# A change to a kernel

A Trainium2 kernel in raw Bass. Each change is traced through the code before it is run; then its result is given, and at the end why.

## The inputs

From the reference program:

~~~python
D_MODEL = 1024
BATCH = 1
SEQ = 2048
DEPTH = 1
PLE_DIM = 256
RWKV_HEADS = 8
RWKV_HEAD_DIM = 64
RWKV_WIDTH = RWKV_HEADS * RWKV_HEAD_DIM
DECAY_LORA = 64
AAA_LORA = 64
MV_LORA = 32
GATE_LORA = 128
LNX_EPS = 64e-5
SWA_Q_HEADS = 8
SWA_KV_HEADS = 2
SWA_HEAD_DIM = 64
SWA_GROUP = SWA_Q_HEADS // SWA_KV_HEADS
SWA_WIDTH = SWA_Q_HEADS * SWA_HEAD_DIM
SWA_KV_WIDTH = SWA_KV_HEADS * SWA_HEAD_DIM
WINDOW = 128
BLOCK = 128
ATTN_SCALE = 1.0 / math.sqrt(SWA_HEAD_DIM)
REL_BUCKETS = 32
REL_MAX_DIST = 128
MIX_WIDTH = RWKV_WIDTH + SWA_WIDTH
D_FF = 4 * D_MODEL
NORM_EPS = 1e-6
RWKV_COLS = 3 * RWKV_WIDTH + DECAY_LORA + AAA_LORA + GATE_LORA
SWA_COLS = SWA_WIDTH + 2 * SWA_KV_WIDTH
IN_COLS = RWKV_COLS + SWA_COLS
kernel_name = "hymba_rwkv7_swa_sink_hybrid"
_drawn_inputs = setup_inputs
def setup_inputs(seed: int = 0) -> dict:
    key = jax.random.key(seed)
    ks = iter(jax.random.split(key, 40))
    f32 = jnp.float32
    def nrm(shape, scale):
        return jax.random.normal(next(ks), shape, f32) * scale
    def gain(shape):
        return 1.0 + nrm(shape, 0.05)
    L, Lm1 = DEPTH, DEPTH - 1
    return {
        "x": nrm((BATCH, SEQ, D_MODEL), 1.0),
        "p": nrm((DEPTH, BATCH, SEQ, PLE_DIM), 1.0),
        "norm_mix_g": gain((L, D_MODEL)),
        "w_in": nrm((L, D_MODEL, IN_COLS), D_MODEL ** -0.5),
        "mu_shift": jax.random.uniform(next(ks), (L, RWKV_COLS), f32),
        "w0": jax.random.uniform(next(ks), (L, RWKV_WIDTH), f32, -5.0, 0.0),
        "w_up": nrm((L, DECAY_LORA, RWKV_WIDTH), 0.1),
        "a0": nrm((L, RWKV_WIDTH), 0.1),
        "a_up": nrm((L, AAA_LORA, RWKV_WIDTH), 0.5 * AAA_LORA ** -0.5),
        "g_up": nrm((L, GATE_LORA, RWKV_WIDTH), GATE_LORA ** -0.5),
        "vres_down": nrm((Lm1, D_MODEL, MV_LORA), D_MODEL ** -0.5),
        "mu_vres": jax.random.uniform(next(ks), (Lm1, MV_LORA), f32),
        "v0": 1.0 + nrm((Lm1, RWKV_WIDTH), 0.1),
        "vres_up": nrm((Lm1, MV_LORA, RWKV_WIDTH), 0.5 * MV_LORA ** -0.5),
        "k_k": 0.85 + nrm((L, RWKV_WIDTH), 0.05),
        "k_a": 1.0 + nrm((L, RWKV_WIDTH), 0.05),
        "r_k": nrm((L, RWKV_HEADS, RWKV_HEAD_DIM), 0.1),
        "lnx_g": gain((L, RWKV_WIDTH)),
        "lnx_b": nrm((L, RWKV_WIDTH), 0.01),
        "sinks": nrm((L, SWA_Q_HEADS), 1.0),
        "rel_bias": nrm((REL_BUCKETS, SWA_Q_HEADS), 0.5),
        "w_out": nrm((L, MIX_WIDTH, D_MODEL), MIX_WIDTH ** -0.5),
        "norm_mlp_g": gain((L, D_MODEL)),
        "w_ff_up": nrm((L, D_MODEL, D_FF), D_MODEL ** -0.5),
        "w_ff_down": nrm((L, D_FF, D_MODEL), D_FF ** -0.5),
        "ple_proj": nrm((L, PLE_DIM, D_MODEL), PLE_DIM ** -0.5),
        "ple_norm_g": gain((L, D_MODEL)),
        "ple_gate": nrm((L, D_MODEL, D_MODEL), D_MODEL ** -0.5),
        "final_norm_g": gain((D_MODEL,)),
    }
def setup_inputs(seed=0):
    import zlib
    import numpy as np
    out = dict(_drawn_inputs(seed))
    spreads = {}
    factors = {'w_up': 3.183,
     'a0': 3.799,
     'k_k': 14.715,
     'k_a': 2.73,
     'lnx_g': 3.455,
     'lnx_b': 30.276,
     'sinks': 8.0,
     'ple_norm_g': 3.36,
     'rel_bias': 3.228}
    for name, (base, spread) in spreads.items():
        noise = np.random.default_rng([zlib.crc32(name.encode()), seed]).standard_normal(out[name].shape)
        drawn = base * np.exp(spread * noise) if base else spread * noise
        out[name] = __import__('jax').numpy.asarray(drawn.astype(out[name].dtype))
    for name, factor in factors.items():
        out[name] = (out[name] * factor).astype(out[name].dtype)
    return out
~~~

## The kernel

This version passes the check below. Parts that the changes do not touch are left out, as marked.

~~~python
from contextlib import ExitStack
import numpy as np
import concourse.bass as bass
from concourse import mybir
F32 = mybir.dt.float32
F32R = mybir.dt.float32r
ALU = mybir.AluOpType
ACT = mybir.ActivationFunctionType
AX = mybir.AxisListType
P = 128
SEQ, D, PLE, FF = 2048, 1024, 256, 4096
DK = D // P
TILES = SEQ // P
HEADS, HD = 8, 64
RW = HEADS * HD
PAIRS = RW // P
# ... lines 17 to 29 left out
SUB = 32
LEVELS = 5
SEEN = P // SUB + 1
KEYS = SEEN * SUB
# ... lines 34 to 96 left out
NORM_DVE = [f"{s}{j}" for j in range(TPB) for s in ("inv", "xn")] + upto("lo", DK)
NORM_ACT = [f"{s}{j}" for j in range(TPB) for s in ("ss", "rms")] + upto("hi", DK)
PROJ_PE = upto("z", ZT)
PROJ_ACT = upto("copy", ZT)
PROJ_DVE = [f"{s}{f}" for f in range(RWT) for s in ("first", "diff", "zs", "keep")]
MIX_PE = (["lora", "gate", "norm", "beta", "alpha", "kappa"] + upto("score", 4) + ["bonus", "av", "att0", "mz0", "mz1", "att1",
           "mz2", "mz3", "mz4", "q", "b", "pv", "uw",
           "sa0", "grow0", "sa1", "grow1", "y", "out"])
MIX_ACT = ["tanh", "sig_g", "kk_sq", "sw", "av", "p_inc", "p_inv", "p_exc", "gate", "beta_t", "avt",
           "exp0", "esink0", "exp1", "esink1", "att", "y_rms"]
logits_of = lambda n: [f"{s}{n}" for s in ("logit", "max", "top", "neg", "gap")]
probs_of = lambda n: [f"{s}{n}" for s in ("den", "inv", "probs", "pt")]
level_of = lambda l: [f"{s}{l}" for s in ("z", "up", "m")]
MIX_DVE = (["kk_raw", "cum", "ascale", "kk_max", "kk_inv", "cumx", "kmod", "kka", "v_t", "alpha", "beta", "rk", "kappa", "ends", "rho", "alpha_t", "kappa_t"]
# ... lines 111 to 117 stand in the diff
        out += step(g, "up") + (tail if g == HG - 1 else []) + step(g, "down")
    return out
FIN_PE = (each("out", 2, 4) + upto("turn", DK)
          + per_group(lambda g, s: [f"up{g}_{i}" for i in range(8)] if s == "up" else [f"down{g}_{n}_{j}" for n in range(2) for j in range(4)],
                      ["pt"])
          + each("ple", 2, 4) + upto("xt", DK) + each("gate", 2, 4))
FIN_PE.insert(FIN_PE.index("up0_0") + 1, "inv_row")
for _turned, _last in (("turn0", "out1_3"), ("xt0", "ple1_3")):
    FIN_PE.remove(_turned)
    FIN_PE.insert(FIN_PE.index(_last), _turned)
FIN_ACT = (upto("ss0_", 4) + upto("ss1_", 3) + upto("hi", 4) + ["ss1_3"] + [f"hi{k}" for k in range(4, DK)] + ["rms", "inv_row"]
           + per_group(lambda g, s: [f"{s}{g}_{i}" for i in range(8) for s in ("square", "exact")] if s == "up" else [], upto("p_hi", 2))
           + each("e_copy", 2, 4)[:-1] + ["x2_hi0", "e_copy1_3"] + [f"x2_hi{k}" for k in range(1, DK)] + [f"{s}{j}" for s in ("ess", "erms") for j in range(4)]
           + each("sig", 2, 4))
FIN_DVE = (each("out_add", 2, 4) + upto("lo", 4) + ["ss"] + [f"lo{k}" for k in range(4, DK)] + ["inv"]
           + per_group(lambda g, s: [f"{s}{g}_{i}" for i in range(8) for s in ("relu", "h_lo")] if s == "up"
                       else [f"down_add{g}_{n}_{j}" for n in range(2) for j in range(4)], upto("p_lo", 2))
           + upto("x2_lo", DK) + [f"{s}{j}" for j in range(4) for s in ("einv", "e_norm")]
           + [f"{s}{n}_{j}" for n in range(2) for j in range(4) for s in ("gmul", "x_add")])
END_ACT = upto("sum0_", 4) + ["sum1_0", "rms0"] + [f"{s}{j - (s == 'left')}" for j in range(1, 4) for s in ("sum1_", "rms", "left")] + ["left3"]
END_DVE = upto("gained", 4) + ["rest"] + [f"{s}{j}" for j in range(4) for s in ("inv", "right")]
# ... lines 139 to 152 stand in the diff
    for i, place in enumerate(places):
        while given < place:
            next(fill)
            given += 1
        next(tiles[i // MIX_STEPS])
    for t in tiles:
        assert next(t, None) is None
    for _ in fill:
        pass
def one_after_another(*parts):
    for p in parts:
        yield from p
def whole_program(norm, proj, mix, fin):
    for part in (norm(0), proj(0)):
        for _ in part:
            pass
    side_by_side(one_after_another(proj(1), proj(2), proj(3)), [mix(t) for t in range(TPB)], BESIDE_PROJ)
    for b in range(1, BLOCKS):
        side_by_side(fin(b - 1), [mix(t) for t in range(b * TPB, (b + 1) * TPB)], BESIDE_FIN)
# ... lines 172 to 178 left out
def finish_layer(nc, x, p, mixT, out, params, consts, ple_g, final_g, w_out, w_up, w_down, w_ple, w_gate, first_block):
# ... lines 180 to 182 left out
    with ExitStack() as ctx:
        sb = lambda n, s, d=F32: ctx.enter_context(nc.sbuf_tensor(n, s, d))
        sem = lambda n: ctx.enter_context(nc.semaphore(n))
        ps = ctx.enter_context(nc.psum_tensor("ps", [P, 8, 512], F32))
# ... lines 187 to 207 left out
        v_raw, v_win = sb("v_raw", [P, P // SUB, KEYS]), sb("v_win", [P, SEEN, P])
# ... lines 209 to 215 left out
        pt = work[:, KK:T1 + 1, :].rearrange("p w t -> p (w t)")[:, 4 * KEYS:12 * KEYS].rearrange("p (kv j t) -> p kv j t", kv=2, j=PAIRS)
# ... lines 217 to 225 left out
        ysum, yvar = sb("ysum", [P, HEADS]), sb("yvar", [P, HEADS])
        xx = work[:, SW, :].rearrange("p (o q t) -> p o q t", o=2, q=HEADS)
        avt, xt64 = work[:, CUM, :], work[:, PINV, :].rearrange("p (q t) -> p q t", q=HEADS)
        wT = four(KK)
        sa, y, ysq = work[:, AV, :], work[:, KM, :], work[:, T1, :]
        attT = pp[:, 0, :, :]
        col = lambda n: par[:, PV[n][0]:PV[n][1]]
        cst = lambda n: con[:, CC[n][0]:CC[n][1]]
        ident = cst("ident")
        gain_of = (col("norm_mix_g"), col("norm_mlp_g"))
        over = lambda a, n: a.unsqueeze(2).broadcast_to([a.shape[0], a.shape[1], n])
        tok64 = lambda c: slice(c * CH, (c + 1) * CH)
        held64 = lambda c, a: tok64(c ^ a)
        four_tiles = [(f, a, c) for f in range(PAIRS) for a, c in ((0, 0), (1, 1), (1, 0), (0, 1))]
# ... lines 240 to 245 stand in the diff
        up_bank = lambda g, i: (i + 3) % 4 if g == 0 else i % 4
        last_up = lambda g, bank: 4 + (bank + 1) % 4 if g == 0 else 4 + bank
        ext, oneh = att_mem[0:HEADS, 0:EXT], att_mem[0:BUCKETS + 1, EXT:2 * EXT]
        relb = att_mem[0:BUCKETS + 1, 2 * EXT:2 * EXT + HEADS]
        par_in, con_in, ext_in, mix_in_c, gain_in = sem("par_in"), sem("con_in"), sem("ext_in"), sem("mix_consts_in"), sem("gain_in")
        ident_in, relb_one, ext_ps, ext_sb, row_st, skew_st, bias_in, set_up = (
            sem("ident_in"), sem("relb_one"), sem("ext_ps"), sem("ext_sb"), sem("row_st"), sem("skew_st"), sem("bias_in"), sem("set_up"))
        raw_in = [*raw_in_pair, sem("raw_in2"), sem("raw_in3")]
        w_hi_done, w_lo_done, w_used = sem("w_hi_done"), sem("w_lo_done"), sem("w_used")
        x_tile_in = [sem(f"x_tile_in{j}") for j in range(TPB)]
        z_stored = [sem("z_stored0"), sem("z_stored1")]
        v_in = sem("v_in")
        rw_in, qkv_in, rw_stored, att_stored = sem("rw_in"), sem("qkv_in"), sem("rw_stored"), sem("att_stored")
        x_in, p_in, h_in, out_stored = sem("x_in"), sem("p_in"), first_in, sem("out_stored")
        norm_pe, norm_act, norm_dve = Marks(sem("norm_pe"), NORM_PE), Marks(sem("norm_act"), NORM_ACT), Marks(sem("norm_dve"), NORM_DVE)
        proj_pe, proj_act, proj_dve = Marks(sem("proj_pe"), PROJ_PE), Marks(sem("proj_act"), PROJ_ACT), Marks(sem("proj_dve"), PROJ_DVE)
        mix_pe, mix_act, mix_dve = (Marks(sem("mix_pe"), MIX_PE), Marks(sem("mix_act"), MIX_ACT),
                                              Marks(sem("mix_dve"), MIX_DVE))
# ... lines 264 to 291 left out
        with nc.Block() as block:
            @block.sync
            def _(sp):
# ... lines 295 to 312 left out
                def load_qkv(t):
# ... lines 314 to 320 left out
                    for i in range(P // SUB):
                        m0 = 0 if t else P // SUB - i
                        cols = slice(t * P + (i + m0) * SUB, t * P + (i + SEEN) * SUB)
                        sp.dma_start(v_raw[sub32(i), :, m0 * SUB:], zT[ZT - 1, :, cols].rearrange("(b d) t -> d b t", d=SUB)).then_inc(qkv_in, 16)
# ... lines 325 to 328 left out
                def load_v(t):
                    stored_z(t)
                    for i in range(P // SUB):
                        cols = slice(PADC + t * P + i * SUB, PADC + t * P + (i + 1) * SUB)
                        sp.dma_start(kappa_t[sub32(i), :].rearrange("d (b t) -> d b t", t=SUB),
# ... lines 334 to 356 left out
                        yield
                        if b < BLOCKS - 1 and f in (10, 12, 14, 16):
                            yield
                    if b == 0:
                        sp.wait_ge(set_up, 7)
                        load_qkv(0)
                        load_rw(0)
                        load_v(0)
                def mix(t):
                    for step in range(MIX_STEPS):
                        if step == 13 and t < TILES - 1:
                            sp.wait_ge(*mix_pe.done(t, "att1"))
                            load_qkv(t + 1)
                        if step == 9 and t < TILES - 1:
# ... lines 371 to 383 stand in the diff
                def fin(b):
                    at = 0
                    def chunk():
                        nonlocal at
                        load_weights(fin_chunk(b, at) + 3)
                        at += 1
                    for i in range(8):
                        chunk()
                        yield
                        if i == 0:
                            if b:
                                sp.wait_ge(*fin_dve.done(b - 1, "x_add1_3"))
                            else:
                                sp.wait_ge(*norm_dve.done(BLOCKS - 1, "xn3"))
# ... lines 398 to 450 left out
            def _(pe):
                T = nc.tensor
# ... lines 453 to 459 left out
                def norm_round(b, r):
# ... lines 461 to 465 left out
                    for k in (2 * r, 2 * r + 1):
                        for j in range(TPB):
                            mm = T.transpose(ps[:, norm_bank(b, k), j * P:(j + 1) * P], e[:, j, k * P:(k + 1) * P], ident)
                    mm.then_inc(norm_pe.mark(f"turn{r}"), 1)
                def norm(b):
                    pe.wait_ge(ident_in, 16)
                    for j in range(TPB):
                        pe.wait_ge(*norm_dve.done(b, f"xn{j}"))
                        for k in range(DK):
                            mm = T.transpose(ps[:, norm_bank(b, k), j * P:(j + 1) * P], e[:, j, k * P:(k + 1) * P], ident)
# ... lines 476 to 478 left out
                def proj(b):
                    hi, lo = hT[b % 2]
                    for f in range(ZT):
# ... lines 482 to 486 left out
                        if b == 0 and f == 1:
                            pe.wait_ge(ext_in, 32)
                            pe.wait_ge(relb_one, 1)
                            T.matmul(ps[0:HEADS, M0, 0:EXT], relb, oneh, start=True, stop=True).then_inc(ext_ps, 1)
                        dst = ps[:, f % 2, :]
                        for k in range(DK):
# ... lines 493 to 495 left out
                            mm = T.matmul(dst, wh, hi[:, k, :], start=(k == 0), stop=False)
                            if k == 0:
                                mm.then_inc(w_used, 1)
                            T.matmul(dst, wh, lo[:, k, :], start=False, stop=False)
                            mm = T.matmul(dst, wl, hi[:, k, :], start=False, stop=(k == DK - 1))
# ... lines 501 to 505 left out
                            norm_round(b + 1, f // 2 - 5)
                            yield
                def mix(t):
                    after = lambda marks, step: pe.wait_ge(*marks.done(t, step))
                    pair = lambda h: (h % 2, h // 2)
                    quad = lambda f, a: a * PAIRS + f
                    def scores(r):
                        for j in (2 * r, 2 * r + 1):
                            for i in range(P // SUB):
                                for kv in range(2):
                                    rows = half64(kv)
                                    mm = T.matmul(ps[sub32(i), M1 + kv, (j % 2) * KEYS:(j % 2 + 1) * KEYS], qT[rows, j, sub32(i)],
                                                  kT[rows, i * SUB:i * SUB + KEYS], start=True, stop=True)
                        mm.then_inc(mix_pe.mark(f"att{r}"), 1)
                    def probs_by_values():
# ... lines 521 to 527 stand in the diff
                        for f in range(PAIRS):
                            mm = T.transpose(ps[:, bank, f * P:(f + 1) * P], src[:, f, :], ident)
                        mm.then_inc(mix_pe.mark(name), 1)
                    if t:
                        pe.wait_ge(*mix_dve.done(t - 1, "rw"))
                    else:
                        pe.wait_ge(ext_sb, 1)
                    yield
                    after(mix_act, "sig_g")
                    for f in range(PAIRS):
                        T.matmul(ps[:, M3, f * P:(f + 1) * P], lora[0:HD, f * P:(f + 1) * P], zs[0:HD, 12, :], start=True, stop=True)
                        mm = T.matmul(ps[:, M0, f * P:(f + 1) * P], lora[HD:P, f * P:(f + 1) * P], zs[HD:P, 12, :], start=True, stop=True)
                    mm.then_inc(mix_pe.mark("lora"), 1)
                    for f in range(PAIRS):
                        mm = T.matmul(ps[:, M1, f * P:(f + 1) * P], gup[:, f * P:(f + 1) * P], zs[:, 13, :], start=True, stop=True)
                    mm.then_inc(mix_pe.mark("gate"), 1)
                    after(mix_act, "kk_sq")
                    for f in range(PAIRS):
                        mm = T.matmul(ps[:, M2, 2 * f:2 * f + 2], four(T1)[:, f, :], ones[:, 0:P:HD], start=True, stop=True)
# ... lines 547 to 551 left out
                    after(mix_act, "gate")
# ... lines 553 to 561 left out
                    after(mix_act, "beta_t")
                    after(mix_dve, "alpha_t")
                    after(mix_dve, "kappa_t")
                    for g in range(2):
                        for f in (2 * g, 2 * g + 1):
                            for src, at in ((four(AV), 0), (four(KM), 2 * CH)):
                                for a in range(2):
                                    for c in range(2):
                                        at_f = (f % 2) * 4 * CH + at
                                        mm = T.matmul(ps[tok64(c), M0 + 2 * g + a, at_f:at_f + 2 * CH], src[half64(a), f, tok64(c)],
                                                      pp[half64(a), :, f, tok64(c)], start=True, stop=True)
# ... lines 573 to 579 left out
                    for n in range(2):
                        for a in range(2):
                            mm = T.matmul(ps[half64(a ^ n), M3 if n else M0, PAIRS * HD:], ones[half64(a), half64(a)],
                                          work[half64(a), KK, n * PAIRS * HD:(n + 1) * PAIRS * HD], start=True, stop=True)
                    mm.then_inc(mix_pe.mark("bonus"), 1)
                    for f, a, c in four_tiles:
                        h = 2 * f + a
                        mm = T.matmul(ps[held64(c, a), M3 if a else M0, f * HD:(f + 1) * HD], bm[tok64(c), h, 2, :],
# ... lines 588 to 592 left out
                    for l in range(LEVELS):
                        after(mix_dve, f"m{l}" if l else "yb")
                        for q in range(HEADS):
                            for i in range(4):
                                mm = T.matmul(ps[sub32(i), M0, (l % 2) * 256 + q * SUB:(l % 2) * 256 + (q + 1) * SUB], ax[sub32(i), q, :],
                                              xx[sub32(i), 1, q, :], start=True, stop=True)
# ... lines 599 to 604 left out
                    for h in range(HEADS):
                        a, f = pair(h)
                        q = quad(f, a)
                        for c in range(2):
                            mm = T.matmul(ps[sub32(2 * c + 1), M0, q * SUB:(q + 1) * SUB], bm[sub32(2 * c), h, 0, SUB:], xx[sub32(2 * c), 0, q, :],
                                          start=True, stop=True)
                    mm.then_inc(mix_pe.mark("q"), 1)
                    yield
                    after(mix_dve, "q")
                    for q in range(HEADS):
                        for c in range(2):
                            mm = T.matmul(ps[sub32(2 * c), M0, 256 + q * SUB:256 + (q + 1) * SUB], ax[sub32(2 * c + 1), q, :], xx[sub32(2 * c + 1), 1, q, :],
                                          start=True, stop=True)
                    mm.then_inc(mix_pe.mark("b"), 1)
                    yield
# ... lines 620 to 628 stand in the diff
                            T.matmul(ps[half64(a), M0 + c, f * CH:(f + 1) * CH], alpha_t[tok64(c), h * HD:(h + 1) * HD],
                                     xt64[tok64(c), quad(f, a), :], start=True, stop=True)
                    for f, a, c in four_tiles:
                        h = 2 * f + a
                        mm = T.matmul(ps[held64(c, a), M2 + a, f * HD:(f + 1) * HD], xt64[tok64(c), quad(f, a), :],
                                      avt[tok64(c), h * HD:(h + 1) * HD], start=(f == 0), stop=False)
                    mm.then_inc(mix_pe.mark("uw"), 1)
                    yield
                    def state_grow(c):
                        for h in range(HEADS):
                            a, f = pair(h)
                            dst = ps[half64(a), M0 + c, f * HD:(f + 1) * HD]
                            mm = T.matmul(dst, beta_t[tok64(c), h * HD:(h + 1) * HD], sa[tok64(c), h * HD:(h + 1) * HD],
                                          start=False, stop=(f == PAIRS - 1))
                        mm.then_inc(mix_pe.mark(f"grow{c}"), 1)
                    after(mix_dve, "wT")
                    pe.wait_ge(set_up, 7)
                    if t:
                        pe.wait_ge(*mix_dve.done(t - 1, "state1"))
                    for h in range(HEADS):
                        a, f = pair(h)
                        mm = T.matmul(ps[held64(0, a), M2 + a, f * HD:(f + 1) * HD], wT[half64(a), f, tok64(0)], state[half64(a), 0, f, :],
                                      start=False, stop=(f == PAIRS - 1))
                    mm.then_inc(mix_pe.mark("sa0"), 1)
                    for h in range(HEADS):
                        a, f = pair(h)
                        for c in range(2):
                            T.matmul(ps[half64(a), M0 + c, f * HD:(f + 1) * HD], kappa_t[tok64(c), h * HD:(h + 1) * HD],
                                     v_t[tok64(c), h * HD:(h + 1) * HD], start=(f == 0), stop=False)
                    yield
                    after(mix_dve, "sa0")
                    state_grow(0)
                    yield
# ... lines 662 to 667 stand in the diff
                                 start=False, stop=(f == PAIRS - 1))
                    for f in range(PAIRS):
                        for a, c in ((0, 0), (1, 1), (0, 1), (1, 0)):
                            mm = into_y(f, a, c, pp[half64(a), 1, f, tok64(c)], state[half64(a), c, f, :], f == 0, False)
                    mm.then_inc(mix_pe.mark("sa1"), 1)
                    yield
                    after(mix_dve, "sa1")
                    state_grow(1)
                    pe.wait_ge(*mix_pe.done(t, "sa1"))
                    for rows_of, src in ((3, v_t), (1, sa)):
                        for f, a, c in four_tiles:
                            h = 2 * f + a
                            mm = into_y(f, a, c, bm[tok64(c), h, rows_of, :], src[tok64(c), h * HD:(h + 1) * HD], False, rows_of == 1 and f == PAIRS - 1)
                    mm.then_inc(mix_pe.mark("y"), 1)
# ... lines 682 to 685 left out
                    for f in range(PAIRS):
                        mm = T.transpose(ps[:, M0, f * P:(f + 1) * P], y[:, f * P:(f + 1) * P], ident)
# ... lines 688 to 690 left out
                def fin(b):
# ... lines 692 to 697 left out
                    def by_tokens(s, hi, lo, k0, j, first, final, name, opens):
                        for k in range(2):
                            ah, al = (a[:, k0 + k, j * P:(j + 1) * P] for a in (hi, lo))
                            wh, wl = (w[:, s, k * 512:(k + 1) * 512] for w in (w_hi, w_lo))
                            mm = T.matmul(ps[:, j, :], ah, wh, start=(first and k == 0), stop=False)
                            if opens and k == 0:
                                mm.then_inc(w_used, 1)
                            T.matmul(ps[:, j, :], ah, wl, start=False, stop=False)
                            mm = T.matmul(ps[:, j, :], al, wh, start=False, stop=(final and k == 1))
                        if final:
                            mm.then_inc(fin_pe.mark(name), 1)
                    def turn(name, low, k):
                        if k >= 4:
                            done(fin_dve, f"{low}{(0, 1, 2, 4)[k - 4]}")
                        for j in range(4):
                            mm = T.transpose(ps[:, turn_bank(k), j * P:(j + 1) * P], xr[:, j, k * P:(k + 1) * P], ident)
# ... lines 714 to 734 left out
                    def up_half(s, g, i, half):
                        bank = up_bank(g, i)
                        for k in range(4 * half, 4 * half + 4):
# ... lines 738 to 740 left out
                            mm = T.matmul(ps[:, bank, :], wh, act_hi[:, k, :], start=(k == 0), stop=False)
                            if k == 0:
                                mm.then_inc(w_used, 1)
                            T.matmul(ps[:, bank, :], wh, act_lo[:, k, :], start=False, stop=False)
                            mm = T.matmul(ps[:, bank, :], wl, act_hi[:, k, :], start=False, stop=(k == DK - 1))
# ... lines 746 to 761 left out
                    for g in range(HG):
                        for i in range(8):
# ... lines 764 to 774 left out
                            if g == 0 and i == 0:
                                done(fin_dve, "inv")
                                for j in range(4):
                                    mm = T.transpose(ps[:, 2, j * P:(j + 1) * P], stat[:, 1, j:j + 1].broadcast_to([P, P]), ident)
                                mm.then_inc(fin_pe.mark("inv_row"), 1)
                            yield
                        if g == HG - 1:
# ... lines 782 to 784 left out
                            for k in range(2):
                                for j in range(4):
                                    mm = T.transpose(ps[:, k, j * P:(j + 1) * P], pin[:, j, k * P:(k + 1) * P], ident)
# ... lines 788 to 845 left out
            def _(act):
# ... lines 847 to 883 left out
                def bias_rows(f):
                    if f == 1:
                        act.wait_ge(ext_ps, 1)
                        S.activation(ext, ps[0:HEADS, M0, 0:EXT], ACT.Copy).then_inc(ext_sb, 1)
# ... lines 888 to 893 left out
                    if f == 12:
                        act.wait_ge(skew_st, 16)
                        for i in range(P // SUB):
                            act.dma_start(bias[sub32(i), :, :], bass.AP(skew, P - 1, [[EXT - 1, SUB], [P * EXT, HEADS], [1, KEYS]])).then_inc(bias_in, 16)
# ... lines 898 to 926 left out
                def mix(t):
# ... lines 928 to 931 left out
                    def exps(r):
# ... lines 933 to 935 left out
                        o.then_inc(mix_act.mark(f"exp{r}"), 1)
                        S.activation(esink[:, :], gap[:, :], ACT.Exp).then_inc(mix_act.mark(f"esink{r}"), 1)
                    def copy(step, dst, src, made):
                        after(mix_pe, made)
                        S.activation(dst, src, ACT.Copy).then_inc(mix_act.mark(step), 1)
                    for step in range(MIX_STEPS):
                        if step == 0:
                            act.wait_ge(rw_in, 16 * (t + 1))
                            S.activation(zs[0:HD, 12, :], zs[0:HD, 12, :], ACT.Tanh).then_inc(mix_act.mark("tanh"), 1)
                            S.activation(zs[:, 13, :], zs[:, 13, :], ACT.Sigmoid).then_inc(mix_act.mark("sig_g"), 1)
                            after(mix_dve, "kk_raw")
                            S.activation(work[:, T1, :], work[:, KK, :], ACT.Square).then_inc(mix_act.mark("kk_sq"), 1)
                        if step == 1:
                            after(mix_pe, "lora")
                            for name, dst, bank, base in (("sw", SW, M3, "w0"), ("av", AV, M0, "a0")):
                                for f in range(PAIRS):
                                    o = S.activation(four(dst)[:, f, :], ps[:, bank, f * P:(f + 1) * P], ACT.Sigmoid, bias=col(base)[:, f:f + 1])
                                o.then_inc(mix_act.mark(name), 1)
                        if step == 3:
                            after(mix_dve, "cum")
                            S.activation(pp[:, 1, :, :], four(CUM), ACT.Exp, scale=-DECAY).then_inc(mix_act.mark("p_inc"), 1)
                            S.activation(four(PINV), four(CUM), ACT.Exp, scale=DECAY).then_inc(mix_act.mark("p_inv"), 1)
                            after(mix_dve, "cumx")
                            if t:
                                act.wait_ge(att_stored, 16 * t)
                            S.activation(pp[:, 0, :, :], four(SW), ACT.Exp, scale=-DECAY).then_inc(mix_act.mark("p_exc"), 1)
                            if t:
                                act.wait_ge(*mix_dve.done(t - 1, "rw_gate"))
                            copy("gate", gate[:, :, :], ps[:, M1, :].rearrange("p (f t) -> p f t", f=PAIRS), "gate")
                        if step == 5:
                            copy("beta_t", beta_t[:, :], ps[:, M1, :], "beta")
                        if step == 8:
                            after(mix_pe, "av")
                            of_head = avt.rearrange("p (f a v) -> p a f v", a=2, v=HD)
                            S.activation(of_head[:, 0], ps[:, M0, 0:PAIRS * HD].rearrange("p (f v) -> p f v", f=PAIRS), ACT.Copy)
                            for c in range(2):
                                o = S.activation(of_head[tok64(c), 1], ps[held64(c, 1), M3, 0:PAIRS * HD].rearrange("p (f v) -> p f v", f=PAIRS), ACT.Copy)
                            o.then_inc(mix_act.mark("avt"), 1)
                        if step in (9, 12):
# ... lines 975 to 982 stand in the diff
                def fin(b):
                    done = lambda marks, step: act.wait_ge(*marks.done(b, step))
                    at = 0
                    def chunk(freed=None):
                        nonlocal at
                        high(fin_chunk(b, at) + 1, freed)
                        at += 1
                    def sums(n, j):
                        done(fin_dve, f"out_add{n}_{j}")
                        if n or j:
                            done(fin_act, f"ss{(4 * n + j - 1) // 4}_{(j - 1) % 4}")
                        S.activation(tmp[:, 0, :], xr[:, j, n * 512:(n + 1) * 512], ACT.Square, accum_out=stat[:, 4 + n, j:j + 1]).then_inc(
                            fin_act.mark(f"ss{n}_{j}"), 1)
                    for i in range(8):
# ... lines 997 to 1135 left out
            def _(dve):
# ... lines 1137 to 1152 left out
                def split_mix(b, c):
                    dve.wait_ge(*h_act.done(b, f"hi{c}"))
                    part = slice(2 * c, 2 * c + 2)
# ... lines 1156 to 1197 left out
                def mix(t):
# ... lines 1199 to 1206 left out
                    def logits(n):
                        after(mix_pe, f"att{n}")
                        for kv in range(2):
                            hs = slice(4 * kv + 2 * n, 4 * kv + 2 * n + 2)
                            o = V.scalar_tensor_tensor(logit[:, 2 * kv:2 * kv + 2, :].rearrange("p h t -> p (h t)"), ps[:, M1 + kv, 0:2 * KEYS], HD ** -0.5,
                                                       bias[:, hs, :].rearrange("p h t -> p (h t)"), ALU.mult, ALU.add)
                        if t == 0:
                            o.then_inc(set_up, 1)
                            dve.wait_ge(set_up, 8 + n)
                            for i in range(P // SUB):
                                before = logit[sub32(i), :, 0:P - i * SUB]
# ... lines 1218 to 1222 left out
                        of_round = sink[:, :].rearrange("p (kv r j) -> p kv r j", kv=2, r=2)[:, :, n, :]
                        two = lambda a: a[:, :].rearrange("p (kv j) -> p kv j", kv=2)
# ... lines 1225 to 1228 left out
                    def probabilities(n):
                        after(mix_act, f"esink{n}")
# ... lines 1231 to 1236 left out
                        V.transpose(pt[:, :, 2 * n:2 * n + 2, :].rearrange("p kv j t -> p kv (j t)"), logit.rearrange("p (kv j) t -> p kv (j t)", kv=2)).then_inc(mix_dve.mark(f"pt{n}"), 1)
                    def chunk_of_sa(c):
                        after(mix_pe, f"sa{c}")
                        for a in range(2):
                            key = over(knorm[tok64(c), :].rearrange("p (f a) -> p a f", a=2)[:, a], HD)
                            o = V.tensor_tensor(sa[tok64(c), :].rearrange("p (f a v) -> p a f v", a=2, v=HD)[:, a],
                                                ps[held64(c, a), M2 + a, 0:PAIRS * HD].rearrange("p (f v) -> p f v", f=PAIRS), key, ALU.mult)
                        o.then_inc(mix_dve.mark(f"sa{c}"), 1)
                    def chunk_of_state(c):
                        after(mix_pe, f"grow{c}")
                        V.tensor_tensor(grow, ps[:, M0 + c, 0:PAIRS * HD].rearrange("p (f v) -> p f v", f=PAIRS), state[:, c, :, :],
                                        ALU.add).then_inc(mix_dve.mark(f"grow{c}"), 1)
                        own(f"grow{c}")
                        V.tensor_tensor(state[:, 1 - c, :, :], grow, ends[:, :, c:c + 1].broadcast_to([P, PAIRS, HD]), ALU.mult).then_inc(
                            mix_dve.mark(f"state{c}"), 1)
# ... lines 1252 to 1254 left out
                    for step in range(MIX_STEPS):
# ... lines 1256 to 1258 left out
                        if step == 2:
                            after(mix_act, "sw")
# ... lines 1261 to 1263 left out
                            after(mix_act, "av")
# ... lines 1265 to 1282 left out
                        if step == 4:
                            after(mix_act, "p_exc")
# ... lines 1285 to 1304 left out
                        if step == 7:
                            for n in range(4):
                                after(mix_pe, f"score{n}")
                                h0 = 4 * (n // 2) + n % 2
                                V.tensor_tensor(bm[:, h0:h0 + 3:2, :, :].rearrange("p h a t -> p h (a t)"),
                                                ps[:, M0 + n, :].rearrange("p (h x) -> p h x", h=2),
                                                cst("score_mask").unsqueeze(1).broadcast_to([P, 2, 4 * CH]), ALU.mult).then_inc(mix_dve.mark(f"mask{n}"), 1)
                        if step == 8:
                            own("mask3")
                            own("kk_inv")
                            for i in range(4):
                                at = (i % 2) * SUB
                                o = V.tensor_tensor(xx[sub32(i), 1, :, :].rearrange("p (a f) t -> p f a t", a=2),
                                                    bm[sub32(i), :, 0, at:at + SUB].rearrange("p (f a) t -> p f a t", a=2),
                                                    over(knorm[sub32(i), :], SUB).rearrange("p (f a) t -> p f a t", a=2), ALU.mult)
                            o.then_inc(mix_dve.mark("init"), 1)
                        if 8 <= step < 8 + LEVELS:
                            l = step - 8
                            if l:
                                after(mix_pe, f"mz{l - 1}")
                                V.tensor_tensor(xx[:, 1, :, :], ps[:, M0, ((l - 1) % 2) * 256:((l - 1) % 2) * 256 + 256].rearrange("p (q t) -> p q t", q=HEADS), xx[:, 1, :, :],
# ... lines 1326 to 1332 left out
                        if step == 8:
                            after(mix_pe, "bonus")
                            after(mix_act, "avt")
                            if t:
                                dve.wait_ge(*mix_dve.done(t - 1, "rw_gate"))
                            bonus = lambda rows, n: ps[rows, M3 if n else M0, PAIRS * HD:].rearrange("p (f t) -> p f t", t=P)
                            V.tensor_tensor(yb[:, 0:2, :], bonus(slice(0, P), 0), v[:, 0:2, :], ALU.mult)
                            for a in range(2):
                                o = V.tensor_tensor(yb[half64(a), 2:4, :], bonus(half64(1 - a), 1), v[half64(a), 2:4, :], ALU.mult)
# ... lines 1342 to 1345 left out
                        if step == 9:
                            dve.wait_ge(qkv_in, 16 * (2 + P // SUB) * (t + 1))
                            if t:
                                dve.wait_ge(*mix_pe.done(t - 1, "pv"))
                            V.transpose(v_win[:, :, :].rearrange("p m (b d) -> p m b d", d=SUB), v_raw[:, :, :].rearrange("p b (m t) -> p m b t", t=SUB)).then_inc(
# ... lines 1351 to 1356 left out
                        if step == 8 + LEVELS:
                            after(mix_pe, f"mz{LEVELS - 1}")
                            V.tensor_tensor(xx[:, 1, :, :], ps[:, M0, 0:256].rearrange("p (q t) -> p q t", q=HEADS), xx[:, 1, :, :],
# ... lines 1360 to 1368 left out
                                            cst("half_sel").rearrange("p (h t) -> p h t", h=2).unsqueeze(1).broadcast_to([P, HEADS, 2, SUB]),
                                            ALU.mult).then_inc(mix_dve.mark("xt64"), 1)
                        if step == 14:
                            after(mix_pe, "q")
                            for c in range(2):
                                rows = sub32(2 * c + 1)
                                o = V.tensor_copy(ax[rows, :, :], ps[rows, M0, 0:256].rearrange("p (q t) -> p q t", q=HEADS))
                            o.then_inc(mix_dve.mark("q"), 1)
                        if step == 14:
                            probabilities(1)
                        if step == 15:
                            after(mix_pe, "b")
                            own("xt64")
                            for c in range(2):
# ... lines 1383 to 1399 stand in the diff
                            V.tensor_scalar(ysum[:, :], ysum[:, :], 1.0 / HD, None, ALU.mult).then_inc(mix_dve.mark("y_mean"), 1)
                            own("y_mean")
                            of_head = lambda rows, a: (ps[rows, M2 + a, PAIRS * HD:].rearrange("p (f v) -> p f v", f=PAIRS),
                                                       over(ysum[rows, :].rearrange("p (f a) -> p a f", a=2)[:, a], HD))
                            y_head = y.rearrange("p (f a v) -> p a f v", a=2, v=HD)
                            V.tensor_tensor(y_head[:, 0], *of_head(slice(0, P), 0), ALU.subtract)
                            for c in range(2):
                                o = V.tensor_tensor(y_head[tok64(c), 1], *of_head(held64(c, 1), 1), ALU.subtract)
                            o.then_inc(mix_dve.mark("y"), 1)
# ... lines 1409 to 1423 stand in the diff
                                o = V.tensor_scalar(rw[:, f, :], ps[:, M0, f * P:(f + 1) * P], ln[:, 0, f:f + 1], ln[:, 1, f:f + 1], ALU.mult, ALU.add)
                            o.then_inc(mix_dve.mark("rw"), 1)
                            own("rw")
                            V.tensor_tensor(rw[:, :, :], rw[:, :, :], yb[:, :, :], ALU.add).then_inc(mix_dve.mark("rw_yb"), 1)
                            own("rw_yb")
                            after(mix_act, "gate")
                            V.tensor_tensor(rw[:, :, :], rw[:, :, :], gate[:, :, :], ALU.mult).then_inc(mix_dve.mark("rw_gate"), 1)
                        yield
                def fin(b):
                    done = lambda marks, step: dve.wait_ge(*marks.done(b, step))
                    half = lambda n: slice(n * 512, (n + 1) * 512)
                    at = 0
                    def chunk():
                        nonlocal at
# ... lines 1438 to 1555 left out
def pack(inputs):
    f = lambda n: np.ascontiguousarray(inputs[n])
    per_feature = lambda a: np.asarray(a).reshape(-1, P).T
# ... lines 1559 to 1605 left out
~~~

## The check

Each version is built for the chip and then run in the instruction-level simulator with its race detector on. The run must end, and the outputs must be finite and agree with the reference within bounds. A version can fail by a data race, a semaphore race, a deadlock, NaN or inf, wrong values, a read of memory that it has not written, or a refusal by the build. The simulator fills memory that was never written with NaN and refuses most reads of bytes that still belong to an earlier tile. The race detector takes semaphore waits and drains, with what follows from them, as order. Queue order serves between TensorE's matmuls and transposes, except in the row-tile case below; on another engine it does not order a compute instruction's write after an earlier compute instruction's read, whatever the distance. It also counts as data races, when nothing orders them, two engines on one PSUM bank and 32-partition quadrant, reads included; two matmuls from different row tiles of one tiling mode into one bank and quadrant; and two Pool instructions in which different Q7 cores both read or both write the same 16 partitions, the cores being counted from each operand's start partition. A wait on an engine's compute instruction covers its earlier compute instructions. Most reads of SBUF or PSUM bytes last written under another tensor's name are refused, padding included.

## Change 1, to the kernel above

~~~diff
--- before.py
+++ after.py
@@ -111,7 +111,7 @@
            + upto("mask", 4) + ["init", "up0", "m0", "yb", "corner"] + logits_of(0) + level_of(1) + ["v_turn"] + level_of(2) + probs_of(0) + level_of(3) + logits_of(1)
            + level_of(4) + [f"z{LEVELS}", "inv_t", "inv", "xt64", "q"] + probs_of(1)
            + ["b", "wT", "sa0", "grow0", "state0", "sa1", "y_sum", "y_mean", "y", "y_sq", "grow1", "state1", "y_var", "y_inv", "y_norm", "rw", "rw_yb", "rw_gate"])
-MIX_STEPS = 26
+MIX_STEPS = 25
 def per_group(step, tail):
     out = []
     for g in range(HG):
@@ -139,14 +139,14 @@
 LAST_ACT = upto("fss", 4) + upto("frms", 4)
 LAST_DVE = [f"{s}{j}" for j in range(4) for s in ("finv", "fout")]
 FIN_CHUNKS = 8 + HG * 16 + 2 + 8
-BESIDE_PROJ = (4, 6, 6, 9, 9, 11, 13, 14, 15, 17, 19, 21, 22, 24, 25, 26, 27, 28, 30, 31, 32, 34, 35, 35, 37, 39, 39, 40, 40, 41, 42,
-               43, 44, 44, 45, 46, 47, 48, 49, 51, 52, 53, 54, 55, 56, 57, 58, 59, 61, 61, 63, 65, 65, 66, 66, 68, 68, 72, 72, 74,
-               75, 77, 78, 79, 80, 81, 82, 83, 84, 84, 85, 85, 86, 87, 88, 88, 90, 91, 91, 92, 92, 93, 95, 97, 97, 98, 99, 101, 103,
-               104, 105, 107, 108, 109, 110, 110, 111, 111, 112, 113, 115, 117, 118, 119)
-BESIDE_FIN = (0, 2, 2, 3, 3, 6, 6, 8, 11, 13, 19, 23, 25, 27, 29, 30, 32, 33, 34, 35, 36, 37, 39, 39, 41, 41, 42, 42, 42, 46, 46,
-               47, 47, 48, 49, 50, 52, 53, 55, 57, 59, 60, 62, 63, 64, 65, 66, 67, 69, 70, 71, 71, 72, 73, 73, 73, 78, 78, 78, 79,
-               80, 82, 84, 85, 87, 89, 91, 93, 95, 96, 97, 98, 100, 101, 104, 104, 105, 105, 106, 106, 106, 110, 110, 111, 112, 112,
-               113, 115, 116, 119, 121, 123, 127, 129, 132, 133, 134, 137, 138, 143, 146, 148, 149, 154)
+BESIDE_PROJ = (4, 6, 6, 9, 9, 11, 13, 14, 15, 17, 19, 21, 22, 24, 25, 26, 27, 30, 31, 32, 34, 35, 35, 37, 39, 39, 40, 40, 41, 42,
+               43, 44, 44, 45, 46, 47, 48, 49, 51, 52, 53, 54, 56, 57, 58, 59, 61, 61, 63, 65, 65, 66, 66, 68, 68, 72, 72, 74,
+               75, 77, 78, 79, 80, 81, 82, 83, 84, 85, 85, 86, 87, 88, 88, 90, 91, 91, 92, 92, 93, 95, 97, 97, 98, 99, 101, 103,
+               104, 105, 107, 108, 109, 110, 111, 111, 112, 113, 115, 117, 118, 119)
+BESIDE_FIN = (0, 2, 2, 3, 3, 6, 6, 8, 11, 13, 19, 23, 25, 27, 29, 30, 32, 34, 35, 36, 37, 39, 39, 41, 41, 42, 42, 42, 46, 46, 47,
+              47, 48, 49, 50, 52, 53, 55, 57, 59, 60, 62, 64, 65, 66, 67, 69, 70, 71, 71, 72, 73, 73, 73, 78, 78, 78, 79, 80, 82,
+              84, 85, 87, 89, 91, 93, 95, 97, 98, 100, 101, 104, 104, 105, 105, 106, 106, 106, 110, 110, 111, 112, 112, 113, 115,
+              116, 119, 121, 123, 127, 129, 132, 134, 137, 138, 143, 146, 148, 149, 154)
 def side_by_side(fill, tiles, places):
     assert len(places) == MIX_STEPS * len(tiles)
     given = 0
@@ -240,6 +240,7 @@
         half64 = lambda a: slice(a * HD, (a + 1) * HD)
         sub32 = lambda i: slice(i * SUB, (i + 1) * SUB)
         M0, M1, M2, M3 = 4, 5, 6, 7
+        AT_PV = slice(3 * P, 4 * P)
         hT = ((h_hi, h_lo), (act_hi, act_lo))
         norm_bank = lambda b, k: 2 + k % 2 if b else k
         turn_bank = lambda k: (0, 1, 2, 3, 0, 1, 2, 0)[k]
@@ -371,13 +372,13 @@
                             sp.wait_ge(*mix_pe.done(t, "gate"))
                             sp.wait_ge(*mix_dve.done(t, "yb"))
                             load_rw(t + 1)
-                        if step == 18:
+                        if step == 17:
                             sp.wait_ge(*mix_act.done(t, "att"))
                             sp.dma_start(mixT[PAIRS:, :, t * P:(t + 1) * P].rearrange("f p t -> p f t"), attT).then_inc(att_stored, 16)
-                        if step == 22 and t < TILES - 1:
+                        if step == 21 and t < TILES - 1:
                             sp.wait_ge(*mix_pe.done(t, "grow1"))
                             load_v(t + 1)
-                        if step == 25:
+                        if step == 24:
                             sp.wait_ge(*mix_dve.done(t, "rw_gate"))
                             sp.dma_start(mixT[0:PAIRS, :, t * P:(t + 1) * P].rearrange("f p t -> p f t"), rw[:, :, :]).then_inc(rw_stored, 16)
                         yield
@@ -521,7 +522,7 @@
                         for m in range(SEEN):
                             for i in range(P // SUB):
                                 for kv in range(2):
-                                    mm = T.matmul(ps[half64(kv), M0 + i, 0:P], v_win[sub32(i), m, half64(kv)],
+                                    mm = T.matmul(ps[half64(kv), M0 + i, AT_PV], v_win[sub32(i), m, half64(kv)],
                                                   pt[sub32(i), kv, :, m * SUB:(m + 1) * SUB], start=(m == 0), stop=(m == SEEN - 1))
                         mm.then_inc(mix_pe.mark("pv"), 1)
                     def tokens_major(name, bank, src):
@@ -620,9 +621,7 @@
                     after(mix_dve, "b")
                     after(mix_dve, "pt1")
                     probs_by_values()
-                    yield
                     after(mix_dve, "xt64")
-                    after(mix_act, "att")
                     for h in range(HEADS):
                         a, f = pair(h)
                         for c in range(2):
@@ -662,6 +661,7 @@
                     def into_y(f, a, c, stationary, moving, start, stop):
                         return T.matmul(ps[held64(c, a), M2 + a, (PAIRS + f) * HD:(PAIRS + f + 1) * HD], stationary, moving, start=start, stop=stop)
                     after(mix_dve, "state0")
+                    after(mix_act, "att")
                     for h in range(HEADS):
                         a, f = pair(h)
                         T.matmul(ps[held64(1, a), M2 + a, f * HD:(f + 1) * HD], wT[half64(a), f, tok64(1)], state[half64(a), 1, f, :],
@@ -975,8 +975,8 @@
                             exps(step // 12)
                         if step == 16:
                             copy("att", attT.rearrange("p j (i t) -> p i j t", i=P // SUB),
-                                 ps[:, M0:M0 + P // SUB, 0:P].rearrange("p i (j t) -> p i j t", j=PAIRS), "pv")
-                        if step == 22:
+                                 ps[:, M0:M0 + P // SUB, AT_PV].rearrange("p i (j t) -> p i j t", j=PAIRS), "pv")
+                        if step == 21:
                             after(mix_dve, "y_var")
                             S.activation(yvar[:, :], yvar[:, :], ACT.Sqrt, scale=1.0 / HD, bias=lnx_eps[:, 0:1]).then_inc(mix_act.mark("y_rms"), 1)
                         yield
@@ -1383,17 +1383,17 @@
                                 rows = sub32(2 * c)
                                 o = V.tensor_copy(xt64[rows, :, SUB:], ps[rows, M0, 256:512].rearrange("p (q t) -> p q t", q=HEADS))
                             o.then_inc(mix_dve.mark("b"), 1)
-                        if step == 17:
+                        if step == 16:
                             after(mix_pe, "uw")
                             V.tensor_copy(wT.rearrange("p f (c t) -> p c f t", c=2),
                                           ps[:, M0:M0 + 2, 0:256].rearrange("p c (f t) -> p c f t", f=PAIRS)).then_inc(mix_dve.mark("wT"), 1)
+                        if step == 17:
+                            chunk_of_sa(0)
                         if step == 18:
-                            chunk_of_sa(0)
+                            chunk_of_state(0)
                         if step == 19:
-                            chunk_of_state(0)
+                            chunk_of_sa(1)
                         if step == 20:
-                            chunk_of_sa(1)
-                        if step == 21:
                             after(mix_pe, "y")
                             V.tensor_reduce(ysum[:, :].rearrange("p (f a) -> p f a", a=2), y_ps, AX.X, ALU.add).then_inc(mix_dve.mark("y_sum"), 1)
                             own("y_sum")
@@ -1409,15 +1409,15 @@
                             own("y")
                             V.tensor_tensor(ysq, y, y, ALU.mult).then_inc(mix_dve.mark("y_sq"), 1)
                             chunk_of_state(1)
-                        if step == 22:
+                        if step == 21:
                             own("y_sq")
                             V.tensor_reduce(yvar[:, :], ysq.rearrange("p (h v) -> p h v", h=HEADS), AX.X, ALU.add).then_inc(mix_dve.mark("y_var"), 1)
-                        if step == 23:
+                        if step == 22:
                             after(mix_act, "y_rms")
                             V.reciprocal(yvar[:, :], yvar[:, :]).then_inc(mix_dve.mark("y_inv"), 1)
                             own("y_inv")
                             V.tensor_tensor(y3, y3, over(yvar[:, :], HD), ALU.mult).then_inc(mix_dve.mark("y_norm"), 1)
-                        if step == 24:
+                        if step == 23:
                             after(mix_pe, "out")
                             dve.wait_ge(rw_stored, 16 * t) if t else None
                             for f in range(PAIRS):
~~~

### Trace

1. The hunks in order.
 - `MIX_STEPS` goes from 26 to 25. This sets the length of the mix generators on each engine.
 - `BESIDE_PROJ` and `BESIDE_FIN` lose entries. They place the steps beside the fill work.
 - `AT_PV = slice(3 * P, 4 * P)` is new, fp32 columns 384:512 of a bank.
 - The sync queue moves its att store from 18 to 17, `load_v` from 22 to 21 and the rw store from 25 to 24.
 - `probs_by_values` writes `ps[half64(kv), M0 + i, AT_PV]` in banks 4 to 7, where it wrote columns 0:128.
 - On PE, the `yield` between pv and uw goes, and `after(mix_act, "att")` goes from before uw.
 - On PE, `after(mix_act, "att")` appears after `after(mix_dve, "state0")`.
 - ACT reads `AT_PV` in its att copy, and `y_rms` moves from step 22 to 21.
 - DVE moves the wT copy from 17 to 16 and everything after it one step earlier.

2. Do the tables still satisfy `assert len(places) == MIX_STEPS * len(tiles)`? With four tiles, 25 * 4 = 100.
 - The rows of `BESIDE_PROJ` hold 30, 28, 28 and 14 entries, which is 100.
 - The rows of `BESIDE_FIN` hold 31, 29, 25 and 15 entries, which is 100.
 - Both rise monotonically and end at 119 and 154, as before. The assertion holds.

3. Does each generator have 25 steps? The sync, ACT and DVE mixes loop over `range(MIX_STEPS)`. PE yields by hand and loses exactly one yield, the one after `probs_by_values()`. Some PE yields stand in left-out lines, but none of those is altered. 26 less one matches 25.

4. DVE step renumbering. `b` stays at 15, wT is now 16, sa0 17, state0 18, sa1 19, the y group 20, y_var 21, y_inv 22 and rw 23. The order of the marks is wT, sa0, grow0, state0, sa1, y_sum and so on, which is the list in `MIX_DVE`. ACT has att at 16 and y_rms at 21, in list order. PE keeps pv, uw, sa0. No mark changes place, so semaphore values still agree.

5. Can the moved waits form a cycle?
 - PE issues pv and then uw, which needs only `xt64` of DVE.
 - ACT att needs pv.
 - DVE wT needs uw.
 - PE later needs `state0`, then att.
 - ACT att needs nothing that PE issues after that wait. ACT's earlier entries, such as `esink1`, precede `pt1`, which PE has already awaited.
 - Sync at 17 waits for att and then stores. Its `load_v` at 21 waits for `grow1`, issued after att.
 
 No cycle appears.

6. What is live in columns 384:512 when pv writes there?
 - Bank M0: the `b` result occupies `256 + q * SUB` for q 0 to 7, so 256:512. DVE reads `ps[rows, M0, 256:512]` and marks `b`. PE holds `after(mix_dve, "b")` before pv, so it is consumed.
 - Banks M1 and M2: scores fill columns 0 to 2 * KEYS = 320, with KEYS = 5 * 32 = 160. DVE consumed them in `logits(1)`, long before `pt1`, which PE awaits.
 - Bank M3: the bonus at 256:512 is read for `yb`, and columns 0:256 by ACT `avt`. `yb` follows `after(mix_act, "avt")` on DVE, and PE awaits later DVE marks, so both are covered.
 
 The pv write is ordered against old readers. The width of 128 columns fits the bank end at 512.

7. Does uw destroy the pv values before ACT reads them?
 - In M0 and M1, uw writes `f * CH:(f + 1) * CH`, f 0 to 3, so columns 0:256.
 - In M2 and M3 it writes `f * HD` ranges, again 0:256.
 - The start flags clear has_written bits over the bank and quadrants, which the Trainium skill's page "PSUM — Partial Sum Buffer" says leaves data unchanged.
 - The pv groups are closed, with m = 4 the last.
 - The kappa and grow matmuls also stay in 0:256.
 - The first matmuls into 384:512 are those of `into_y`, at `(PAIRS + f) * HD`, so 256:512. They come after the moved att wait.
 
 The bytes are therefore disjoint, and the att values would be right if address overlap were the only concern.

8. Is the bank itself kept to one engine? The ACT copy at step 16 reads `ps[:, M0:M0 + P // SUB, AT_PV]`. P // SUB is 4, so it reads banks 4, 5, 6 and 7 over partitions 0 to 127, all four quadrants. Its gate is `copy(..., "pv")`, that is, `after(mix_pe, "pv")`. PE, right after marking pv, meets only `after(mix_dve, "xt64")`. DVE produced `xt64` before `q`, `pt1` and `b`, and PE has already awaited `b` and `pt1`, so this wait is already met. PE then issues matmuls into `ps[half64(a), M0 + c, ...]`. The first, h = 0, a = 0, c = 0, writes bank 4 on partitions 0:64, quadrants 0 and 1. The next goes to bank 5, and the `four_tiles` loop reaches banks 6 and 7.

9. Is there any indirect order between that ACT read and uw?
 - ACT before uw would need PE to wait on `mix_act` att or on something following it. The removed line was that wait. The waits left before uw are `b`, `pt1` and `xt64` of the same t, all made without att.
 - uw before ACT would need ACT to wait on `uw` or later. ACT waits on `pv` only.
 
 Neither direction exists. For t = 0 the two instructions both become ready on pv. The same holds at t = 7 and t = 15, since no term depends on t.

10. The check counts two engines on one bank and quadrant as a data race, reads included, whatever the columns. The PSUM page says the same of the silicon: a TensorE write beside a ScalarE read collides even at disjoint columns of the bank, and the guard has to be by bank and quadrant. Splitting columns with `AT_PV` does not provide that.

11. Further pairs of the same kind follow. DVE wT reads `ps[:, M0:M0 + 2, 0:256]` at step 16 after uw, also unordered with the ACT copy. So are the sa0 matmuls into `M2 + a` and the kappa matmuls into `M0 + c`. The moved wait comes only after all of these.

12. Do SBUF overlays add a fault? wT lies on `four(KK)`, inside the region of `pt`. DVE writes it after `uw`, whose mark covers the earlier pv reads of `pt`. `attT` is `pp[:, 0, :, :]`. After pv, PE reads only `pp[:, 1]`, and `pp[:, 0]` is rewritten for the next tile behind `att_stored`. Nothing is wrong there.

13. Weighing. The tables, marks, cycle question and address ranges all hold, so a build refusal, hang or wrong values are unlikely. The unordered pair of ACT att copy and uw matmuls shares banks 4 to 7 on every quadrant, in the first tile already and on every schedule. The forecast is a data race through a PSUM bank conflict.

Verdict before the run: it fails with a data race (chance of passing: 4 in 100).

### Result

The version failed with a data race.

~~~text
PsumBankConflict: PSUM bank conflict (core 0): Activation READ(ps) and the earlier PE WRITE(ps) both use PSUM bank 4, partitions 0-31, and nothing orders them: the earlier instruction is PE instruction #1218 and engine Activation is only synchronized with PE instructions through #1209.
Prior Instruction I-3010 :  PE Matmult out=[dt.float32@ps_set+2176:[[4096, 64], [1, 64]]] in=[dt.float32@work_set+1152:[[3584, 64], [1, 64]], dt.float32@alpha_t_set+256:[[512, 64], [1, 64]]] start_tensor_calc=True stop_tensor_calc=True tile_size=(64, 64) tile_position=(0, 0) 
Current Instruction I-21506 : ACT Activation wait:S[mix_pe]>=22 out=[dt.float32@pp_set:[[1024, 128], [32, 4], [128, 4], [1, 32]]] in=[dt.float32@ps_set+2432:[[4096, 128], [512, 4], [1, 128]], 0, 1, 0] func=ActivationFunctionType.Copy  update:S[mix_act]++1
~~~

## Trying a fix

Steps 8 and 9 found this: the Activation read at `ps_set+2432` is att's `AT_PV`, PE #1218 at `ps_set+2176` is a uw matmul, both in bank 4, partitions 0-31. Activation knows PE only through #1209. The att wait must precede uw, which also covers step 11's pairs.

~~~diff
--- before.py
+++ after.py
@@ -623,4 +623,5 @@
                     probs_by_values()
                     after(mix_dve, "xt64")
+                    after(mix_act, "att")
                     for h in range(HEADS):
                         a, f = pair(h)
@@ -662,5 +663,4 @@
                         return T.matmul(ps[held64(c, a), M2 + a, (PAIRS + f) * HD:(PAIRS + f + 1) * HD], stationary, moving, start=start, stop=stop)
                     after(mix_dve, "state0")
-                    after(mix_act, "att")
                     for h in range(HEADS):
                         a, f = pair(h)
~~~

Every uw matmul now follows the att copy, and the wT, sa0, kappa and later accesses follow uw, so banks 4 to 7 pass from one engine to the next in order. The removed yield, the 25 steps and `AT_PV` stay. The new risk is a deadlock: PE waits for ACT within the merged step, and some fill lines are left out. ACT's att needs only pv and earlier fill work, so a pass is likely. Chance of passing: 88 in 100.

The patched version passed the check.

The run confirms that the build, the race detector and the values pass with the att wait before uw; it was not run on a chip. The patch cures the fault. It gives up the overlap of uw with the att copy and takes back the moved wait, so `AT_PV` now serves no ordering. A wait for uw on ACT could mend it too, if wT and sa0 were ordered against the copy. Neither hunk was tested alone.

## Why change 1 failed

The rule that decides is that of the check and of the Trainium skill's page "PSUM — Partial Sum Buffer": two engines on one bank and 32-partition quadrant need an order, whatever their columns. Before the change, `after(mix_act, "att")` ahead of uw gave it. A chip would be harmed if the two overlap: the page measures `PSUM_COLLISION` and wrong reads for such a pair.

The trace in hindsight. Steps 8 to 10 decided it. Recounted and right: both tables hold 100 entries, scores fill 0:320, uw fills 0:256.

Step 12 is false in "wT lies on `four(KK)`, inside the region of `pt`": `pt` takes columns 640:1920 counted from `KK`, while `four(KK)` is 0:512. The forecast did not rest on it.

Step 11's further pairs, those of wT and of the sa0 and kappa matmuls with the att copy, were unordered too. In the patched version they follow from the one wait: wT comes behind uw, and the sa0 and kappa matmuls stand later in the PE queue. Step 3 rested partly on left-out PE yields; the run reached the simulator, so the generator assertions held. The deadlock that the try's forecast weighed did not occur.

To carry over. When a wait is moved because two PSUM accesses now use disjoint columns, list every access, on any engine, to the same bank and 32-partition quadrant that the wait ordered at its old place. Each pair on two engines needs an order, directly or through other waits, whatever its columns.
